# A change to a kernel

A Trainium2 kernel in Tile. Each change is traced through the code before it is run; then its result is given, and at the end why.

## The inputs

From the reference program:

~~~python
D_MODEL = 2048
BATCH = 1
SEQ = 256
DEPTH = 1
DEC_BATCH = 8
DEC_SEQ = 1
PAST_LEN = 2048
PAGE_SIZE = 128
D_MIX = 2 * D_MODEL
D_CONV_GRP = D_MIX // 4
D_SSM = D_MIX - D_CONV_GRP
HEAD_DIM = 64
N_SSM_HEADS = D_SSM // HEAD_DIM
N_SSM_GROUPS = 8
HEADS_PER_GROUP = N_SSM_HEADS // N_SSM_GROUPS
D_STATE = 128
SSM_CONV_W = 4
CONV_MOD_W = 31
CHUNK = 128
D_XBC = D_SSM + 2 * N_SSM_GROUPS * D_STATE
D_IN_PROJ = 2 * D_CONV_GRP + D_SSM + D_XBC + N_SSM_HEADS
D_FF = 5632
PLE_DIM = 256
EPS = 1e-6
kernel_name = "hymba_conformer_ssd_macaron_step"
~~~

The reference program's inputs, by name, type and shape:

~~~text
x_prompt: float32 [1, 256, 2048]
x_sample: float32 [8, 1, 2048]
state_conv_mod: float32 [1, 8, 30, 1024]
state_ssm_conv: float32 [1, 8, 3, 5120]
state_ssm: float32 [1, 8, 48, 64, 128]
p_prompt: float32 [1, 1, 256, 256]
p_sample: float32 [1, 8, 1, 256]
norm_ffn1_pre: float32 [1, 2048]
w_ffn1_gate: float32 [1, 2048, 5632]
w_ffn1_up: float32 [1, 2048, 5632]
w_ffn1_down: float32 [1, 5632, 2048]
norm_ffn1_post: float32 [1, 2048]
norm_mix_pre: float32 [1, 2048]
w_in: float32 [1, 2048, 10288]
conv_mod_w: float32 [1, 31, 1024]
conv_mod_b: float32 [1, 1024]
conv_mod_ln_g: float32 [1, 1024]
conv_mod_ln_b: float32 [1, 1024]
ssm_conv_w: float32 [1, 4, 5120]
ssm_conv_b: float32 [1, 5120]
dt_bias: float32 [1, 48]
a_log: float32 [1, 48]
d_skip: float32 [1, 48]
ssm_norm_g: float32 [1, 3072]
w_out: float32 [1, 4096, 2048]
norm_mix_post: float32 [1, 2048]
norm_ffn2_pre: float32 [1, 2048]
w_ffn2_gate: float32 [1, 2048, 5632]
w_ffn2_up: float32 [1, 2048, 5632]
w_ffn2_down: float32 [1, 5632, 2048]
norm_ffn2_post: float32 [1, 2048]
norm_ple_pre: float32 [1, 2048]
w_ple_gate: float32 [1, 2048, 2048]
w_ple_proj: float32 [1, 256, 2048]
norm_ple_post: float32 [1, 2048]
~~~

## The kernel

This version passes the check below.

~~~python
from collections import deque
from contextlib import ExitStack, nullcontext
import concourse.bass as bass
import concourse.tile as tile
from concourse import mybir
from concourse._compat import with_exitstack
from concourse.masks import make_identity
F32 = mybir.dt.float32
F32R = mybir.dt.float32r
AF = mybir.ActivationFunctionType
ALU = mybir.AluOpType
AX = mybir.AxisListType
LN_EXP = "natural_log_exp_and_others"
TABLES = {
    AF.Silu: "silu_and_others", AF.Sigmoid: "sigmoid_and_others", AF.Exp: LN_EXP, AF.Ln: LN_EXP,
}
P = 128
NP_ = 256
NS = 8
T = NP_ + NS
XSTRIDE = 576
DM = 2048
KD = DM // P
FF = 5632
KF = FF // P
CM = 8
GRP = 8
HPG = 6
NH = 48
KW = 31
EPS = 1e-6
MT_A, MT_B, MT_Z, MT_X, MT_BM, MT_CM, MT_DT = 0, 8, 16, 40, 64, 72, 80
FF_CHUNKS = [(0, 16), (16, 32), (32, 44)]
FIRST_FF, FIRST_PG = 7, 7
GLU_IN = (1, 2, 4, 6)
def _in_order():
    out = [("dt", MT_DT)]
    glu = 0
    def pair():
        nonlocal glu
        out.append(("gb", MT_B + glu))
        out.append(("ga", MT_A + glu))
        glu += 1
    for g in range(GRP):
        z = [("z", MT_Z + 3 * g + j) for j in range(3)]
        if g == 0:
            out.extend(z)
            out.append(("C", MT_CM))
        out.append(("B", MT_BM + g))
        out.append(("x", MT_X + 3 * g))
        if g in GLU_IN:
            pair()
        out.extend(("x", MT_X + 3 * g + j) for j in (1, 2))
        if g + 1 < GRP:
            out.append(("C", MT_CM + g + 1))
        if g:
            out.extend(z)
    while glu < CM:
        pair()
    return out
IN_ORDER = _in_order()
def _plan():
    plan = []
    k16 = list(range(KD))
    def ffn(i):
        gu = f"gu{i}"
        for q in range(8):
            plan.append((gu, k16[2 * q : 2 * q + 2], list(range(FIRST_FF))))
        for lo, hi in FF_CHUNKS:
            for m in range(max(2 * lo, FIRST_FF), 2 * hi):
                plan.append((gu, k16, [m]))
            for m in range(KD):
                plan.append((f"dn{i}", list(range(lo, hi)), [m]))
    ffn(1)
    for q in range(2):
        plan.append(("pp", [0, 1], list(range(8 * q, 8 * q + 8))))
    first = [m for _, m in IN_ORDER[:4]]
    for q in range(4):
        plan.append(("in", k16[4 * q : 4 * q + 4], first))
    for _, m in IN_ORDER[4:]:
        plan.append(("in", k16, [m]))
    for q in range(6):
        plan.append(("out", list(range(CM + 4 * q, CM + 4 * q + 4)), [0, 1, 2, 3]))
    for m in range(4, KD, 2):
        for q in range(3):
            plan.append(("out", list(range(CM + 8 * q, CM + 8 * q + 8)), [m, m + 1]))
    for m in range(0, KD, 2):
        plan.append(("out", list(range(CM)), [m, m + 1]))
    ffn(2)
    for q in range(8):
        plan.append(("pg", k16[2 * q : 2 * q + 2], list(range(FIRST_PG))))
    for m in range(FIRST_PG, KD):
        plan.append(("pg", k16, [m]))
    return plan
PLAN = _plan()
_COLS = {}
_off = 0
for _n, _w in (
    ("ffn1_pre", KD), ("ffn1_post", KD), ("mix_pre", KD), ("mix_post", KD),
    ("ffn2_pre", KD), ("ffn2_post", KD), ("ple_pre", KD), ("ple_post", KD),
    ("cmw", CM * KW), ("cmb", CM), ("lng", CM), ("lnb", CM),
    ("scw", 160), ("scb", 40), ("dsk", 24), ("sng", 24), ("dtb", 1), ("alog", 1),
):
    _COLS[_n] = (_off, _w)
    _off += _w
NV = _off
class Weights:
    AHEAD = 2
    def __init__(self, tc, pool, w):
        self.tc, self.pool, self.w = tc, pool, w
        self.at = 0
        self.done = []
    def load(self, between=()):
        tc, nc, i = self.tc, self.tc.nc, len(self.done)
        n = len(PLAN[i][1]) * len(PLAN[i][2])
        src = self.w[i, :, : n * P].rearrange("p (n c) -> p n c", n=n)
        tiles = []
        with nullcontext() if between else tc.high_priority(offset=1000):
            for a in range(0, n, 8):
                if a // 8 < len(between):
                    between[a // 8]()
                m = min(8, n - a)
                raw, hi, lo = (
                    self.pool.tile([P, 8, P], t, tag=tag, bufs=bufs, name=f"{tag}{i}_{a}")[:, :m, :]
                    for t, tag, bufs in ((F32, "wraw", 4), (F32R, "whi", 4), (F32R, "wlo", 4))
                )
                self.dma = nc.sync.dma_start(raw, src[:, a : a + m, :])
                self.hi = nc.scalar.copy(hi, raw).ins
                self.lo = nc.vector.tensor_tensor(out=lo, in0=raw, in1=hi.bitcast(F32), op=ALU.subtract).ins
                tiles += [(hi[:, k, :], lo[:, k, :]) for k in range(m)]
        self.done.append(tiles)
    def next(self):
        want = min(self.at + 1 + self.AHEAD, len(PLAN))
        while len(self.done) < want:
            self.load()
        tiles, self.done[self.at] = self.done[self.at], None
        self.at += 1
        return tiles
@with_exitstack
def kernel_body(ctx: ExitStack, tc: tile.TileContext, a: dict):
    nc = tc.nc
    PS = bass.MemoryType.PSUM
    cpool = ctx.enter_context(tc.tile_pool(name="cpool", bufs=1))
    xpool = ctx.enter_context(tc.tile_pool(name="xpool", bufs=32))
    wpool = ctx.enter_context(tc.tile_pool(name="wpool", bufs=4))
    apool = ctx.enter_context(tc.tile_pool(name="apool", bufs=1))
    actx = ctx.enter_context(ExitStack())
    ps = ctx.enter_context(tc.tile_pool(name="ps", bufs=3, space=PS))
    acc_ps = actx.enter_context(tc.tile_pool(name="acc_ps", bufs=5, space=PS))
    dram = ctx.enter_context(tc.tile_pool(name="dram", bufs=1, space=bass.MemoryType.DRAM))
    uid = [0]
    def nm(s):
        uid[0] += 1
        return f"{s}_{uid[0]}"
    def acc_tile():
        return acc_ps.tile([P, T], F32, tag="acc", bufs=5, name=nm("acc"))
    def ps_tile(shape):
        return ps.tile(shape, F32, tag="ps", bufs=3, name=nm("ps"))
    def tmp():
        return apool.tile([P, T], F32, tag="tmp", bufs=6, name=nm("tmp"))
    def act_tile():
        t = xpool.tile([P, XSTRIDE], F32R, tag="act", bufs=32, name=nm("act"))
        return t[:, : 2 * T].rearrange("p (i t) -> p i t", i=2)
    def ytile():
        return apool.tile([P, T], F32, tag="y", bufs=16, name=nm("y"))
    def h_tile():
        return apool.tile([P, 4, T], F32, tag="h", bufs=4, name=nm("h"))
    def rtile():
        return apool.tile([P, T], F32, tag="rr", bufs=3, name=nm("rr"))
    def V(name, i=0):
        o = _COLS[name][0] + i
        return vec[:, o : o + 1]
    def tt(out, in0, in1, op, eng=None):
        return (eng or nc.vector).tensor_tensor(out=out, in0=in0, in1=in1, op=op)
    def stt(out, in0, scalar, in1, op0, op1):
        return nc.vector.scalar_tensor_tensor(
            out=out, in0=in0, scalar=scalar, in1=in1, op0=op0, op1=op1
        )
    order = {"last": None, "set": None}
    def after(ins):
        if order["last"] is not None:
            tc.add_manual_dep(
                ins, order["last"].name,
                mybir.DependencyInfo(mybir.DependencyClass.NoSync, mybir.DependencyReason.DATA),
                reason="table order",
            )
        order["last"] = ins
    def table(name):
        if order["set"] != name:
            order["set"] = name
            after(nc.scalar.preload_act_table_set(name).ins)
    def act(out, in_, func, bias=0.0, scale=1.0):
        if func in TABLES:
            table(TABLES[func])
        i = nc.scalar.activation(out=out, in_=in_, func=func, bias=bias, scale=scale)
        if func in TABLES:
            after(i.ins)
        return i
    traced = [None]
    def mm3(acc, wt, x, first, last):
        hi, lo = wt
        nc.tensor.matmul(acc, hi, x[:, 0, :], start=first, stop=False)
        nc.tensor.matmul(acc, hi, x[:, 1, :], start=False, stop=False)
        traced[0] = nc.tensor.matmul(acc, lo, x[:, 0, :], start=False, stop=last).ins
        return traced[0]
    def split(x, gain=None):
        t = act_tile()
        if gain is None:
            nc.scalar.copy(t[:, 0, :], x)
            tt(t[:, 1, :], x, t[:, 0, :].bitcast(F32), ALU.subtract)
        else:
            act(t[:, 0, :], x, AF.Identity, scale=gain)
            stt(t[:, 1, :], x, gain, t[:, 0, :].bitcast(F32), ALU.mult, ALU.subtract)
        return t
    class SumSq:
        def __init__(self, n, tag="run", pool=None, direct=1, fast=False, eng=None, urgent=False):
            self.n, self.i, self.tag, self.pool = n, 0, tag, pool or apool
            self.eng, self.urgent = eng or nc.gpsimd, urgent
            self.direct, self.fast, self.parts = direct, fast, []
        def add(self, x):
            if self.i == 0:
                self.run = self.pool.tile([P, T], F32, tag=self.tag, bufs=1, name=nm("run"))
                act(self.run, x, AF.Square)
                self.parts.append(self.run)
                self.i = 1
            else:
                s = tmp()
                if self.i == self.n - 1 and self.fast:
                    tt(s, x, x, ALU.mult)
                else:
                    with tc.high_priority() if self.urgent and self.i == self.n - 1 else nullcontext():
                        act(s, x, AF.Square)
                self.add_plain(s)
        def add_plain(self, s):
            if self.i == 0:
                self.run = self.pool.tile([P, T], F32, tag=self.tag, bufs=1, name=nm("run"))
                nc.scalar.copy(self.run, s)
                self.parts.append(self.run)
            elif self.i < self.n - self.direct:
                tt(self.run, self.run, s, ALU.add, self.eng)
            else:
                self.parts.append(s)
            self.i += 1
        def total(self, behind=None):
            p = ps_tile([P, T])
            with tc.issue_after(behind) if behind is not None else nullcontext():
                for i, s in enumerate(self.parts):
                    nc.tensor.matmul(p, ones, s, start=i == 0, stop=i == len(self.parts) - 1)
            return p
    def rsqrt(out, x, bias=0.0, scale=1.0):
        act(out, x, AF.Ln, bias=bias, scale=scale)
        act(out, out, AF.Exp, scale=-0.5)
    def rms_scale(p, n):
        r = rtile()
        rsqrt(r, p, eps1, 1.0 / n)
        return r
    vec = cpool.tile([P, NV], F32, name="vec")
    ident = cpool.tile([P, P], F32, name="ident")
    make_identity(nc, ident)
    ones = cpool.tile([P, P], F32, name="ones")
    nc.gpsimd.memset(ones, 1.0)
    eps1 = cpool.tile([P, 1], F32, name="eps1")
    nc.gpsimd.memset(eps1, EPS)
    ws = Weights(tc, wpool, a["w"])
    h4 = [h_tile() for _ in range(4)]
    def H(k):
        return h4[k // 4][:, k % 4, :]
    bg = deque()
    def gemm_first(xs, kts, nunits, nm=4, late=None):
        accs = [ps_tile([P, T]) if m < nm - 5 else acc_tile() for m in range(nm)]
        n = 0
        per = len(kts) // nunits
        for _ in range(nunits):
            w = ws.next()
            for kk in range(per):
                for m in range(nm):
                    i = mm3(accs[m], w[nm * kk + m], xs[kts[n]], n == 0, n == len(kts) - 1)
                n += 1
                if late and n == len(kts) - 2:
                    late(i)
        return accs
    def gemm_one(xs, kts, nunits=1):
        acc = acc_tile()
        n = 0
        for _ in range(nunits):
            for wt in ws.next():
                mm3(acc, wt, xs[kts[n]], n == 0, n == len(kts) - 1)
                n += 1
        assert n == len(kts)
        return acc
    def ffn(xs, sq, done):
        r, eq = rtile(), rtile()
        def scale(behind):
            p = sq.total(behind)
            rsqrt(r, p, eps1, 1.0 / DM)
            nc.vector.tensor_scalar(
                out=eq, in0=p, scalar1=EPS / P, scalar2=EPS * EPS * DM / P, op0=ALU.mult, op1=ALU.add
            )
        mids = {}
        def gate(pg):
            g = tmp()
            tt(g, pg, r, ALU.mult)
            act(g, g, AF.Silu)
            return g
        def mid(f, g, pu):
            p = tmp()
            tt(p, g, pu, ALU.mult)
            mids[f] = split(p)
        accs = gemm_first(xs, k16, 8, FIRST_FF, scale)
        def column(m):
            return accs[m] if m < FIRST_FF else gemm_one(xs, k16)
        ys = [None] * KD
        for c, (lo, hi) in enumerate(FF_CHUNKS):
            for f in range(lo, hi):
                g = gate(column(2 * f))
                mid(f, g, column(2 * f + 1))
                if bg and f % 2 and f > 2:
                    bg.popleft()()
            for m in range(KD):
                acc = gemm_one(mids, list(range(lo, hi)))
                if bg and m % 8 == 4:
                    bg.popleft()()
                if c == 0:
                    ys[m] = ytile()
                    nc.scalar.copy(ys[m], acc)
                else:
                    with tc.high_priority() if m == KD - 1 else nullcontext():
                        tt(ys[m], ys[m], acc, ALU.add)
                if c == len(FF_CHUNKS) - 1:
                    done(m, ys[m])
            for f in range(lo, hi):
                del mids[f]
        return ys, eq
    def ffn_scale(ysq, eq):
        ysq.parts.insert(0, eq)
        rs = rtile()
        with tc.high_priority():
            rsqrt(rs, ysq.total(), scale=4.0 / DM)
        return rs
    def residual(k, y, rs, gain):
        t = tmp()
        stt(t, y, V(gain, k), rs, ALU.mult, ALU.mult)
        tt(H(k), H(k), t, ALU.add)
    k16 = list(range(KD))
    xs = []
    def load_x(k):
        if not k:
            nc.sync.dma_start(vec[:, :KD], a["vec"][:, :KD])
        nc.sync.dma_start(h4[k // 4][:, k % 4 : k % 4 + 2, :], a["x"][:, k : k + 2, :])
        xs.extend(split(H(i), V("ffn1_pre", i)) for i in (k, k + 1))
    for q in range(8):
        ws.load([lambda k=2 * q: load_x(k)])
    nc.sync.dma_start(vec[:, KD:], a["vec"][:, KD:])
    sq = SumSq(KD, eng=nc.vector)
    for k in range(KD):
        sq.add(H(k))
    shist = cpool.tile([P, 40, NS], F32, name="shist")
    vhist = cpool.tile([P, CM, NS], F32, name="vhist")
    ectx = ctx.enter_context(ExitStack())
    ep = ectx.enter_context(tc.tile_pool(name="early", bufs=1))
    def hist_ssm():
        sst = ep.tile([P, 3, 40, NS], F32, name="sst")
        with tc.issue_after(ws.dma.ins):
            nc.sync.dma_start(a["xold"], a["sst"][:, 1:])
            nc.sync.dma_start(sst, a["sst"])
        o = _COLS["scw"][0]
        scw = vec[:, o : o + 160].rearrange("p (c k) -> p c k", k=4)
        for k in range(3):
            tt(sst[:, k], sst[:, k], scw[:, :, k].unsqueeze(2).to_broadcast([P, 40, NS]), ALU.mult, nc.gpsimd)
        tt(shist, sst[:, 0], sst[:, 1], ALU.add, nc.gpsimd)
        tt(shist, shist, sst[:, 2], ALU.add, nc.gpsimd)
    def hist_mod():
        cst = ep.tile([P, KW - 1, CM, NS], F32, name="cst")
        with tc.issue_after(ws.dma.ins):
            nc.sync.dma_start(a["cold"], a["cst"][:, 1:])
            nc.sync.dma_start(cst, a["cst"])
        o = _COLS["cmw"][0]
        cmw = vec[:, o : o + CM * KW].rearrange("p (c k) -> p c k", k=KW)
        for k in range(KW - 1):
            tt(cst[:, k], cst[:, k], cmw[:, :, k].unsqueeze(2).to_broadcast([P, CM, NS]), ALU.mult, nc.gpsimd)
            if k:
                tt(cst[:, 0], cst[:, 0], cst[:, k], ALU.add, nc.gpsimd)
        nc.gpsimd.tensor_copy(vhist, cst[:, 0])
    bg.append(hist_ssm)
    bg.append(hist_mod)
    ysq, hy, yy = (SumSq(KD, f"run{i}", ep, urgent=not i) for i in range(3))
    def done1(m, y):
        ysq.add(y)
        if m == 1:
            table(LN_EXP)
        act(y, y, AF.Identity, scale=V("ffn1_post", m))
        t = ep.tile([P, T], F32, tag="hy", bufs=3, name=nm("hy"))
        tt(t, H(m), y, ALU.mult)
        hy.add_plain(t)
        yy.add(y)
    pacts = []
    def load_p():
        pt = act_tile().bitcast(F32)
        nc.sync.dma_start(pt, a["p"])
        pacts.extend(split(pt[:, k, :]) for k in range(2))
    ys, eq = ffn(xs, sq, done1)
    load_p()
    rs = ffn_scale(ysq, eq)
    q2 = tmp()
    tt(q2, yy.total(), rs, ALU.mult)
    stt(q2, hy.total(), 2.0, q2, ALU.mult, ALU.add)
    tt(q2, q2, rs, ALU.mult)
    stt(q2, eq, P / EPS, q2, ALU.mult, ALU.add)
    r = rtile()
    rsqrt(r, q2, scale=1.0 / DM)
    pproj = dram.tile([P, KD, T], F32, name="pproj")
    for q in range(2):
        w = ws.next()
        for m in range(8):
            acc = acc_tile()
            mm3(acc, w[m], pacts[0], True, False)
            mm3(acc, w[8 + m], pacts[1], False, True)
            if m % 2 == 0:
                t = act_tile().bitcast(F32)
            nc.scalar.copy(t[:, m % 2, :], acc)
            if m % 2:
                nc.sync.dma_start(pproj[:, 8 * q + m - 1 : 8 * q + m + 1, :], t)
    us = []
    for k in range(KD + 2):
        if k < KD:
            t = tmp()
            tt(t, ys[k], rs, ALU.mult, nc.gpsimd if k % 2 and k > 2 else nc.vector)
            tt(H(k), H(k), t, ALU.add, nc.gpsimd if k else nc.vector)
        if k >= 2:
            t = tmp()
            stt(t, H(k - 2), V("mix_pre", k - 2), r, ALU.mult, ALU.mult)
            us.append(split(t))
    ectx.close()
    hsave = dram.tile([P, KD, T], F32, name="hsave")
    for q in range(4):
        nc.sync.dma_start(hsave[:, 4 * q : 4 * q + 4, :], h4[q])
    mctx = ctx.enter_context(ExitStack())
    mp = mctx.enter_context(tc.tile_pool(name="mp", bufs=1))
    tri = mp.tile([P, P], F32, name="tri")
    nc.gpsimd.memset(tri, 1.0)
    nc.gpsimd.affine_select(
        out=tri, in_=tri, pattern=[[1, P]], compare_op=ALU.is_ge, fill=0.0, base=0, channel_multiplier=-1
    )
    tm = mp.tile([P, 2, 2, NH], F32, name="tm")
    acs = mp.tile([P, 2, NH], F32, name="acs")
    dte = mp.tile([P, 2, NH], F32, name="dte")
    cd = mp.tile([P, NH], F32, name="cd")
    dtp = mp.tile([P, 24, NS], F32, name="dtp")
    eap = cpool.tile([P, 24, NS], F32, name="eap")
    xds = cpool.tile([P, 24, NS], F32, name="xds")
    xos = {}
    d_dt = dram.tile([2, NH, NS], F32, name="d_dt")
    d_cs = dram.tile([NH, NP_], F32, name="d_cs")
    d_bc = dram.tile([GRP, 2, NS, P], F32, name="d_bc")
    def do_dt(acc):
        t3 = h_tile()
        xb, e, u = (t3[:NH, i, :] for i in range(3))
        act(xb, acc[:NH], AF.Identity, bias=V("dtb")[:NH])
        act(e, xb, AF.Abs)
        act(e, e, AF.Exp, scale=-1.0)
        nc.vector.tensor_scalar(out=u, in0=e, scalar1=1.0, scalar2=None, op0=ALU.add)
        ln = tmp()[:NH]
        act(ln, u, AF.Ln)
        nc.vector.tensor_scalar(out=u, in0=u, scalar1=-1.0, scalar2=1e-30, op0=ALU.add, op1=ALU.max)
        nc.vector.reciprocal(out=u, in_=u)
        stt(u, ln, 1e-30, u, ALU.max, ALU.mult)
        tt(u, u, e, ALU.mult)
        dt = e
        stt(dt, xb, 0.0, u, ALU.max, ALU.add)
        na = mp.tile([P, 1], F32, name="na")
        act(na[:NH], V("alog")[:NH], AF.Exp)
        dta = u
        nc.vector.tensor_scalar(
            out=dta, in0=dt, scalar1=na[:NH], scalar2=-1.0, op0=ALU.mult, op1=ALU.mult
        )
        nc.sync.dma_start(d_dt[0], dt[:, NP_:])
        return dt, dta
    def do_sums(dt, dta):
        pt = ps_tile([P, 2, 2, NH])
        for c in range(2):
            for i, s in ((0, dt), (1, dta)):
                nc.tensor.transpose(pt[:, c, i, :], s[:, P * c : P * c + P], ident[:NH, :NH])
        nc.scalar.copy(tm, pt)
        pf = ps_tile([P, 2, P])
        for c in range(2):
            nc.tensor.matmul(pf[:NH, c, :], tm[:, c, 1, :], tri, start=True, stop=True)
        cs = tmp()[:NH]
        nc.scalar.copy(cs[:, :NP_].rearrange("h (c l) -> h c l", c=2), pf[:NH])
        nc.sync.dma_start(d_cs, cs[:, :NP_])
        pc = ps_tile([P, 2, 2, NH])
        for c in range(2):
            nc.tensor.matmul(pc[:, 0, c, :], tri, tm[:, c, 1, :], start=True, stop=True)
            nc.tensor.matmul(pc[:, 1, c, :], ones, tm[:, c, 1, :], start=True, stop=True)
        nc.scalar.copy(acs, pc[:, 0])
        tt(dte, pc[:, 1], acs, ALU.subtract)
        nc.scalar.copy(cd, pc[:, 1, 1, :])
    def do_exps(dta):
        act(dte, dte, AF.Exp)
        act(cd, cd, AF.Exp)
        ed = mp.tile([P, NS], F32, name="ed")
        act(ed[:NH], dta[:, NP_:], AF.Exp)
        nc.sync.dma_start(d_dt[1], ed[:NH])
    def load_dt():
        for i, dst in ((0, dtp), (1, eap)):
            for q in range(2):
                nc.sync.dma_start(
                    dst[64 * q : 64 * q + 64],
                    d_dt[i].rearrange("(j q) b -> q j b", q=2)[q].partition_broadcast(64),
                )
    def xo_piece(i):
        g = i // 3 if i < 24 else (i - 24) % 8
        return g // 2, (i - 6 * (g // 2) if i < 24 else 6 + (i - 24) // 8 * 2 + g % 2)
    def xo_runs(q):
        return [((6 * q, 6), 0), ((24 + 2 * q, 2), 6), ((32 + 2 * q, 2), 8)]
    def do_conv(acc, i, out):
        q, e = xo_piece(i)
        if q not in xos:
            xos[q] = [mp.tile([P, 10, 3 + NS], F32, tag="xo", bufs=2, name=nm("xo")), 0]
        nc.scalar.copy(xos[q][0][:, e, :], acc[:, NP_ - 3 :])
        xos[q][1] += 1
        if xos[q][1] == 10:
            t = xos[q][0]
            for (lo, n), src in xo_runs(q):
                nc.sync.dma_start(a["xo"][:, lo : lo + n, :], t[:, src : src + n, :])
        act(out, acc, AF.Identity, bias=V("scb", i), scale=V("scw", 4 * i + 3))
        for d in range(1, 4):
            stt(out[:, d:NP_], acc[:, : NP_ - d], V("scw", 4 * i + 3 - d), out[:, d:NP_], ALU.mult, ALU.add)
        tt(out[:, NP_:], out[:, NP_:], shist[:, i, :], ALU.add)
        act(out, out, AF.Silu)
    outk = {}
    def keep(k, x):
        if k < CM + 16:
            outk[k] = split(x)
        else:
            outk[k] = x
    def out_tile(k):
        return tmp() if k < CM + 16 else ytile()
    vout = []
    def do_glu(i, pb, pa):
        if i < len(GLU_IN) + 2:
            v = apool.tile([P, T], F32, tag="v", bufs=2, name=nm("v"))
        else:
            v = yp.tile([P, T], F32, tag="v2", bufs=4, name=nm("v"))
        act(v, pb, AF.Exp, scale=-1.0)
        act(v, v, AF.Ln, bias=1.0)
        act(v, v, AF.Exp, scale=-1.0)
        tt(v, v, pa, ALU.mult)
        nc.sync.dma_start(a["vo"][i], v[:, NP_ - 30 :])
        o = ytile()
        vout.append(o)
        act(o, v, AF.Identity, bias=V("cmb", i), scale=V("cmw", i * KW + KW - 1))
        tt(o[:, NP_:], o[:, NP_:], vhist[:, i, :], ALU.add)
        for d in range(1, KW):
            bg.append(
                lambda d=d: stt(
                    o[:, d:NP_], v[:, : NP_ - d], V("cmw", i * KW + KW - 1 - d), o[:, d:NP_], ALU.mult, ALU.add
                )
            )
    def do_ln():
        sq = SumSq(CM, direct=0)
        for v in vout:
            sq.add_plain(v)
        p = sq.total()
        sq = SumSq(CM, direct=0)
        for v in vout:
            stt(v, p, -1.0 / (CM * P), v, ALU.mult, ALU.add)
            sq.add(v)
        r = rms_scale(sq.total(), CM * P)
        for i, v in enumerate(vout):
            tt(v, v, r, ALU.mult)
            act(v, v, AF.Silu, bias=V("lnb", i), scale=V("lng", i))
            outk[i] = split(v)
    sums = {}
    def load_sums(g):
        hs = slice(HPG * g, HPG * g + HPG)
        ab = [mp.tile([P, HPG, P], F32, tag="ab", bufs=2, name=nm("ab")) for _ in range(2)]
        for c, t in enumerate(ab):
            nc.sync.dma_start(t, d_cs[hs, P * c : P * c + P].partition_broadcast(P))
        ea = mp.tile([P, 3, P], F32, tag="ea", bufs=1, name=nm("ea"))
        for q in range(2):
            nc.sync.dma_start(
                ea[64 * q : 64 * q + 64],
                d_cs[hs, P:].rearrange("(j q) l -> q j l", q=2)[q].partition_broadcast(64),
            )
        sums[g] = ab, ea
    def decays(g):
        ab, ea = sums.pop(g)
        with tc.issue_after(ws.hi):
            for c, t in enumerate(ab):
                for h in range(HPG):
                    i = HPG * g + h
                    act(t[:, h, :], t[:, h, :], AF.Relu, bias=acs[:, c, i : i + 1], scale=-1.0)
                act(t, t, AF.Exp, scale=-1.0)
            act(ea, ea, AF.Exp)
        return ab, ea
    def to_memory(g, i, t):
        pr = ps_tile([P, P])
        nc.tensor.transpose(pr[:NS], t[:, NP_:], ident)
        rows = mp.tile([P, P], F32, tag="rows", bufs=1, name=nm("rows"))
        nc.scalar.copy(rows[:NS], pr[:NS])
        nc.sync.dma_start(d_bc[g, i], rows[:NS])
    cbcs, h0s, ychs = {}, {}, {}
    def load_cbc(g):
        cbcs[g] = mp.tile([P, NS, P], F32, tag="cbc", bufs=1, name=nm("cbc"))
        with tc.issue_after(ws.dma.ins):
            nc.sync.dma_start(cbcs[g], d_bc[g, 1].partition_broadcast(P))
    def load_state(g, j):
        h0s[g, j] = mp.tile([P, NS, P], F32, tag="h0", bufs=2, name=nm("h0"))
        with tc.issue_after(ws.dma.ins):
            nc.sync.dma_start(h0s[g, j], a["hst"][3 * g + j])
    def state_times_c(g, j):
        if not j:
            ychs[g] = mp.tile([P, 3, NS], F32, tag="ych", bufs=1, name=nm("ych"))
        h0 = h0s.pop((g, j))
        with tc.issue_after(ws.lo):
            tt(h0, h0, cbcs[g], ALU.mult)
            nc.vector.tensor_reduce(out=ychs[g][:, j, :], in_=h0, op=ALU.add, axis=AX.X)
    def decay_cb(bf, cf, ab):
        pcb = ps_tile([P, 2, P])
        for c in range(2):
            cols = slice(P * c, P * c + P)
            nc.tensor.matmul(pcb[:, c, :], bf[:, cols], cf[:, cols], start=True, stop=True)
        for c in range(2):
            cb = rtile()[:, :P]
            tt(cb, pcb[:, c, :], tri, ALU.mult)
            tt(ab[c], ab[c], cb.unsqueeze(1).to_broadcast([P, HPG, P]), ALU.mult)
    def ssd(g, bf, cf, xt, ab, ea):
        hs = slice(HPG * g, HPG * g + HPG)
        y = h_tile()[:, :3, :]
        xdt, btm = [], []
        for c in range(2):
            pt = ps_tile([P, 4, P])
            cols = slice(P * c, P * c + P)
            for j in range(3):
                nc.tensor.transpose(pt[:, j, :], xt[:, j, cols], ident)
            nc.tensor.transpose(pt[:, 3, :], bf[:, cols], ident)
            t = mp.tile([P, HPG, 64], F32, tag="xdt", bufs=2, name=nm("xdt"))
            tt(
                t, pt[:, :3, :].rearrange("p j (q d) -> p (j q) d", q=2),
                tm[:, c, 0, hs].unsqueeze(2).to_broadcast([P, HPG, 64]), ALU.mult,
            )
            xdt.append(t)
            b = rtile()[:, :P]
            nc.scalar.copy(b, pt[:, 3, :])
            btm.append(b)
        states = []
        for c in range(2):
            t = mp.tile([P, HPG, 64], F32, tag="xde", bufs=1, name=nm("xde"))
            tt(t, xdt[c], dte[:, c, hs].unsqueeze(2).to_broadcast([P, HPG, 64]), ALU.mult)
            pst = ps_tile([P, HPG, 64])
            nc.tensor.matmul(pst, btm[c], t, start=True, stop=True)
            s = mp.tile([P, HPG, 64], F32, tag="st", bufs=2, name=nm("st"))
            if c == 0:
                nc.scalar.copy(s, pst)
            else:
                tt(s, states[0], cd[:, hs].unsqueeze(2).to_broadcast([P, HPG, 64]), ALU.mult)
                tt(s, s, pst, ALU.add)
                nc.sync.dma_start(a["nsp"][g], s.rearrange("p h d -> p (h d)"))
            states.append(s)
        s0 = states[0].rearrange("p h d -> p (h d)")
        for j in range(3):
            pd = ps_tile([P, NP_])
            for c in range(2):
                for q in range(2):
                    nc.tensor.matmul(
                        pd[64 * q : 64 * q + 64, P * c : P * c + P],
                        xdt[c][:, 2 * j + q, :], ab[c][:, 2 * j + q, :], start=True, stop=True,
                    )
            stt(y[:, j, :NP_], xt[:, j, :NP_], V("dsk", 3 * g + j), pd, ALU.mult, ALU.add)
        po = ps_tile([P, 3, P])
        for j in range(3):
            nc.tensor.matmul(po[:, j, :], s0[:, P * j : P * j + P], cf[:, P:NP_], start=True, stop=True)
        tt(ea, ea, po, ALU.mult)
        tt(y[:, :, P:NP_], y[:, :, P:NP_], ea, ALU.add)
        return y
    def ssd_samples(g, bf, cf, xt, y):
        to_memory(g, 0, bf)
        js = slice(3 * g, 3 * g + 3)
        ych = ychs.pop(g)
        prod = mp.tile([P, NS], F32, tag="prod", bufs=1, name=nm("prod"))
        tt(prod, bf[:, NP_:], cf[:, NP_:], ALU.mult)
        pcs = ps_tile([P, NS])
        nc.tensor.matmul(pcs, ones, prod, start=True, stop=True)
        tt(xds[:, js, :], xt[:, :, NP_:], dtp[:, js, :], ALU.mult)
        tt(ych, ych, eap[:, js, :], ALU.mult)
        sy = mp.tile([P, 3, NS], F32, tag="sy", bufs=1, name=nm("sy"))
        tt(sy, xds[:, js, :], pcs.unsqueeze(1).to_broadcast([P, 3, NS]), ALU.mult)
        tt(ych, ych, sy, ALU.add)
        o = _COLS["dsk"][0] + 3 * g
        tt(sy, xt[:, :, NP_:], vec[:, o : o + 3].unsqueeze(2).to_broadcast([P, 3, NS]), ALU.mult)
        tt(y[:, :, NP_:], ych, sy, ALU.add)
    def gate_begin(g, y, zs):
        tt(y, y, zs, ALU.mult)
        sq = SumSq(3, direct=0, eng=nc.vector)
        for j in range(3):
            sq.add(y[:, j, :])
        return g, y, sq
    def gate_end(g, y, sq):
        t = tmp()
        rsqrt(t, sq.total(traced[0]), eps1, 1.0 / 384)
        for j in range(3):
            k = CM + 3 * g + j
            o = out_tile(k)
            stt(o, y[:, j, :], V("sng", 3 * g + j), t, ALU.mult, ALU.mult)
            keep(k, o)
    first = gemm_first(us, k16, 4)
    nglu = 0
    bcs, gated, summed = {}, [], []
    for n, (kind, m) in enumerate(IN_ORDER):
        acc = first[n] if n < 4 else gemm_one(us, k16)
        if kind == "dt":
            dt, dta = do_dt(acc)
        elif kind == "B":
            g = m - MT_BM
            bcs[g, 0] = mp.tile([P, T], F32, tag="b", bufs=2, name=nm("b"))
            do_conv(acc, m - MT_X, bcs[g, 0])
            if g:
                gated.append(gate_begin(g - 1, y, zs))
                load_sums(g)
                if g == 1:
                    load_cbc(1)
            else:
                do_sums(dt, dta)
                load_cbc(0)
            load_state(g, 0)
            load_state(g, 1)
        elif kind == "C":
            g = m - MT_CM
            bcs[g, 1] = mp.tile([P, T], F32, tag="c", bufs=2, name=nm("c"))
            do_conv(acc, m - MT_X, bcs[g, 1])
            to_memory(g, 1, bcs[g, 1])
            if 1 <= g <= 2:
                state_times_c(g - 1, 2)
                ssd_samples(g - 1, bcs[g - 1, 0], bcs[g - 1, 1], xt, y)
        elif kind == "x":
            g, j = divmod(m - MT_X, 3)
            if j == 0:
                xt = h_tile()[:, :3, :]
            if j == 1:
                if g == 0:
                    do_exps(dta)
                ab, ea = decays(g)
            do_conv(acc, m - MT_X, xt[:, j, :])
            late = 0 if g > 1 else 1
            if j >= late:
                state_times_c(g, j - late)
            if j == late:
                load_state(g, 2)
            if j == 0:
                if g:
                    gate_end(*gated.pop())
                else:
                    load_sums(0)
            if j == 1:
                decay_cb(bcs[g, 0], bcs[g, 1], ab)
                if g == 0:
                    load_dt()
            if j == 2:
                y = ssd(g, bcs[g, 0], bcs[g, 1], xt, ab, ea)
                if g > 1:
                    ssd_samples(g, bcs[g, 0], bcs[g, 1], xt, y)
        elif kind == "z":
            g, j = divmod(m - MT_Z, 3)
            if j == 0:
                zs = h_tile()[:, :3, :]
            act(zs[:, j, :], acc, AF.Silu)
            if j == 0 and 0 < g < GRP - 1:
                load_cbc(g + 1)
        elif kind == "gb":
            pb = acc
            if nglu == len(GLU_IN):
                gated.append(gate_begin(GRP - 1, y, zs))
        elif kind == "ga":
            do_glu(nglu, pb, acc)
            nglu += 1
            if nglu == len(GLU_IN) + 1:
                gate_end(*gated.pop())
                mctx.close()
                yctx = ctx.enter_context(ExitStack())
                yp = yctx.enter_context(tc.tile_pool(name="yp", bufs=1))
            if nglu == CM:
                bg.append(do_ln)
        for _ in range(4):
            if bg:
                bg.popleft()()
    for k in range(CM + 16, CM + 24):
        outk[k] = split(outk[k])
    ys = [None] * KD
    def out1(m, acc):
        ys[m] = ytile() if m < 8 else yp.tile([P, T], F32, tag="y2", bufs=8, name=nm("y2"))
        nc.scalar.copy(ys[m], acc)
        for _ in range(10):
            if bg:
                bg.popleft()()
    def gemm_pair(kts):
        accs = [acc_tile() for _ in range(2)]
        for u in range(0, len(kts), 8):
            w = ws.next()
            for m in range(2):
                for i in range(8):
                    mm3(accs[m], w[2 * i + m], outk[kts[u + i]], u + i == 0, u + i == len(kts) - 1)
        return accs
    accs = gemm_first(outk, list(range(CM, CM + 24)), 6, 4)
    for m in range(4):
        out1(m, accs[m])
    for m in range(4, KD, 2):
        accs = gemm_pair(list(range(CM, CM + 24)))
        out1(m, accs[0])
        out1(m + 1, accs[1])
    while bg:
        bg.popleft()()
    ysq = SumSq(KD, urgent=True)
    for m in range(0, KD, 2):
        accs = gemm_pair(list(range(CM)))
        if m < 8:
            h4[m // 2] = h_tile()
            with tc.issue_after(ws.dma.ins):
                nc.sync.dma_start(h4[m // 2], hsave[:, 2 * m : 2 * m + 4, :])
        for i in range(2):
            with tc.high_priority() if m + i == KD - 1 else nullcontext():
                tt(ys[m + i], ys[m + i], accs[i], ALU.add)
            ysq.add(ys[m + i])
        if m == 0:
            table(LN_EXP)
    def update_input(rs, post, pre):
        xs, sq = [], SumSq(KD, eng=nc.vector)
        for k in range(KD + 2):
            if k < KD:
                with tc.high_priority() if k < 2 else nullcontext():
                    residual(k, ys[k], rs, post)
                    xs.append(split(H(k), V(pre, k)))
            if k >= 2:
                sq.add(H(k - 2))
        return xs, sq
    with tc.high_priority():
        rs = rms_scale(ysq.total(), DM)
    xs, sq = update_input(rs, "mix_post", "ffn2_pre")
    yctx.close()
    uctx = ctx.enter_context(ExitStack())
    up = uctx.enter_context(tc.tile_pool(name="up", bufs=2))
    def update(j, bb):
        s = up.tile([P, NS, P], F32, tag="s", bufs=3, name=nm("s"))
        with tc.issue_after(ws.dma.ins):
            nc.sync.dma_start(s, a["hst"][j])
        tt(s, s, eap[:, j, :].unsqueeze(2).to_broadcast([P, NS, P]), ALU.mult, nc.gpsimd)
        for b in range(NS):
            stt(s[:, b, :], bb[:, b, :], xds[:, j, b : b + 1], s[:, b, :], ALU.mult, ALU.add)
        nc.sync.dma_start(a["nss"][j], s)
    bbs = {}
    def update_all(j):
        if j % 3 == 0:
            bbs[0] = up.tile([P, NS, P], F32, tag="bb", bufs=2, name=nm("bb"))
            with tc.issue_after(ws.dma.ins):
                nc.sync.dma_start(bbs[0], d_bc[j // 3, 0].partition_broadcast(P))
        update(j, bbs[0])
    for j in range(24):
        bg.append(lambda j=j: update_all(j))
    ysq = SumSq(KD, urgent=True)
    def done2(m, y):
        ysq.add(y)
        if m == 1:
            table(LN_EXP)
    ys, eq = ffn(xs, sq, done2)
    assert not bg
    uctx.close()
    rs = ffn_scale(ysq, eq)
    xs, sq = update_input(rs, "ffn2_post", "ple_pre")
    r = rtile()
    esq = SumSq(KD, fast=True)
    accs = gemm_first(
        xs, k16, 8, FIRST_PG, lambda behind: rsqrt(r, sq.total(behind), eps1, 1.0 / DM)
    )
    gp = ctx.enter_context(tc.tile_pool(name="gp", bufs=1))
    e4 = []
    for m in range(KD):
        if m % 4 == 0:
            e4.append(gp.tile([P, 4, T], F32, tag="e4", bufs=4, name=nm("e4")))
            with tc.issue_after(ws.dma.ins):
                nc.sync.dma_start(e4[-1], pproj[:, m : m + 4, :])
        e = e4[-1][:, m % 4, :]
        acc = accs[m] if m < FIRST_PG else gemm_one(xs, k16)
        t = tmp()
        tt(t, acc, r, ALU.mult)
        act(t, t, AF.Sigmoid)
        tt(e, e, t, ALU.mult)
        esq.add(e)
        act(e, e, AF.Identity, scale=V("ple_post", m))
    actx.close()
    tps = ctx.enter_context(tc.tile_pool(name="tps", bufs=1, space=PS))
    total = esq.total()
    sums = []
    for k in TAIL_TENSOR:
        p = tps.tile([P, T], F32, tag="sum", bufs=3, name=nm("sum"))
        tc.keep_in_program_order(nc.tensor.matmul(p, ident, H(k), start=True, stop=False))
        sums.append(p)
    rp = ps_tile([P, T])
    rs = rtile()
    act(rs, total, AF.Ln, bias=eps1, scale=1.0 / DM)
    act(rp, rs, AF.Exp, scale=-0.5)
    act(rs, rs, AF.Exp, scale=-0.5)
    def pair(t, k, n):
        return t[k // 4][:, k % 4 : k % 4 + n, :]
    def rows(r, n):
        return r.unsqueeze(1).to_broadcast([P, n, T])
    def store(k, n):
        nc.sync.dma_start(a["y"][:, k : k + n, :], pair(h4, k, n))
    for k, n in TAIL_GENERAL:
        e, h = pair(e4, k, n), pair(h4, k, n)
        tc.keep_in_program_order(tt(e, e, rows(rs, n), ALU.mult, nc.gpsimd))
        tc.keep_in_program_order(tt(h, h, e, ALU.add, nc.gpsimd))
        store(k, n)
    for k, n in TAIL_VECTOR:
        e, h = pair(e4, k, n), pair(h4, k, n)
        on_pe = [i for i in range(k, k + n) if i in TAIL_TENSOR]
        if on_pe:
            tc.keep_in_program_order(tt(e, e, rows(rp, n), ALU.mult))
            for i in on_pe:
                p = sums[TAIL_TENSOR.index(i)]
                nc.tensor.matmul(p, ident, pair(e4, i, 1)[:, 0, :], start=False, stop=True)
                nc.scalar.copy(H(i), p)
                store(i, 1)
            continue
        t = tps.tile([P, 2, 512], F32, tag="prod", bufs=1, name=nm("prod"))[:, :n, :T]
        tc.keep_in_program_order(tt(t, e, rows(rp, n), ALU.mult))
        tc.keep_in_program_order(tt(h, h, t, ALU.add))
        store(k, n)
TAIL_VECTOR = [(0, 2), (2, 1), (3, 1), (4, 2), (6, 2), (8, 2), (10, 2)]
TAIL_TENSOR = [0, 1, 2]
TAIL_GENERAL = [(12, 2), (14, 2)]
_OUTS = [
    ("y", (P, KD, T)),
    ("vo", (CM, P, KW - 1 + NS)),
    ("cold", (P, KW - 2, CM, NS)),
    ("xo", (P, 40, 3 + NS)),
    ("xold", (P, 2, 40, NS)),
    ("nsp", (GRP, P, HPG * 64)),
    ("nss", (24, P, NS, P)),
]
def _tiles(m):
    k, n = m.shape
    return m.reshape(k // P, P, n // P, P)
def _feat(v):
    return v.reshape(v.shape[0] // P, P, *v.shape[1:]).swapaxes(0, 1)
def layout(inp):
    import numpy as np
    f32 = np.float32
    g = {k: np.asarray(v)[0] for k, v in inp.items() if k not in ("x_prompt", "x_sample")}
    mats = {}
    for i in (1, 2):
        gu = np.stack([_tiles(g[f"w_ffn{i}_gate"]), _tiles(g[f"w_ffn{i}_up"])], axis=3)
        mats[f"gu{i}"] = gu.reshape(KD, P, 2 * KF, P)
        mats[f"dn{i}"] = _tiles(g[f"w_ffn{i}_down"])
    win = np.zeros((DM, 81 * P), f32)
    win[:, : 80 * P + NH] = g["w_in"]
    mats["in"] = _tiles(win)
    mats["out"] = _tiles(g["w_out"])
    mats["pp"] = _tiles(g["w_ple_proj"])
    mats["pg"] = _tiles(g["w_ple_gate"])
    w = np.zeros((len(PLAN), P, 16 * P), f32)
    for i, (name, kts, mts) in enumerate(PLAN):
        u = mats[name][kts][:, :, mts].transpose(1, 0, 2, 3)
        w[i, :, : u.shape[1] * u.shape[2] * P] = u.reshape(P, -1)
    xs = np.concatenate([np.asarray(inp["x_prompt"])[0], np.asarray(inp["x_sample"])[:, 0]], axis=0)
    ps = np.concatenate([g["p_prompt"][0], g["p_sample"][:, 0]], axis=0)
    vec = np.zeros((P, NV), f32)
    def put(name, v):
        o, n = _COLS[name]
        vec[: v.shape[0], o : o + n] = v.reshape(v.shape[0], n)
    for n in ("ffn1_pre", "ffn1_post", "mix_pre", "mix_post", "ffn2_pre", "ffn2_post", "ple_pre", "ple_post"):
        put(n, _feat(g[f"norm_{n}"]))
    put("cmw", _feat(g["conv_mod_w"].T))
    put("cmb", _feat(g["conv_mod_b"]))
    put("lng", _feat(g["conv_mod_ln_g"]))
    put("lnb", _feat(g["conv_mod_ln_b"]))
    put("scw", _feat(g["ssm_conv_w"].T))
    put("scb", _feat(g["ssm_conv_b"]))
    put("dsk", _feat(np.repeat(g["d_skip"], 64)))
    put("sng", _feat(g["ssm_norm_g"]))
    put("dtb", g["dt_bias"][:, None])
    put("alog", g["a_log"][:, None])
    st = g["state_ssm"]
    arrays = {
        "w": w,
        "x": _feat(xs.T),
        "p": _feat(ps.T),
        "vec": vec,
        "cst": g["state_conv_mod"].reshape(NS, KW - 1, CM, P).transpose(3, 1, 2, 0),
        "sst": g["state_ssm_conv"].reshape(NS, 3, 40, P).transpose(3, 1, 2, 0),
        "hst": st.reshape(NS, 24, P, P).transpose(1, 2, 0, 3),
    }
    return {k: np.ascontiguousarray(v) for k, v in arrays.items()}
def build(arrays):
    import concourse.bacc as bacc
    nc = bacc.Bacc("TRN2", target_bir_lowering=False, num_devices=1)
    aps = {}
    for name, v in arrays.items():
        aps[name] = nc.dram_tensor(f"in_{name}", v.shape, mybir.dt.from_np(v.dtype), kind="ExternalInput").ap()
    for name, shape in _OUTS:
        aps[name] = nc.dram_tensor(f"out_{name}", shape, F32, kind="ExternalOutput").ap()
    with tile.TileContext(nc, schedule_with_timeline_sim=True) as tc:
        kernel_body(tc, aps)
    return nc
def collect(o):
    import numpy as np
    y = o["y"].transpose(2, 1, 0).reshape(T, DM)
    vo = o["vo"].transpose(2, 0, 1).reshape(KW - 1 + NS, CM * P)
    cold = o["cold"].transpose(3, 1, 2, 0).reshape(NS, KW - 2, CM * P)
    xo = o["xo"].transpose(2, 1, 0).reshape(3 + NS, 40 * P)
    xold = o["xold"].transpose(3, 1, 2, 0).reshape(NS, 2, 40 * P)
    nsp = o["nsp"].reshape(GRP, P, HPG, 64).transpose(0, 2, 3, 1).reshape(NH, 64, P)
    nss = o["nss"].transpose(2, 0, 1, 3).reshape(NS, NH, 64, P)
    c = np.ascontiguousarray
    return (
        c(y[None, :NP_]),
        c(y[NP_:, None]),
        c(vo[None, None, : KW - 1]),
        c(xo[None, None, :3]),
        c(nsp[None, None]),
        c(np.concatenate([cold, vo[KW - 1 :, None]], axis=1)[None]),
        c(np.concatenate([xold, xo[3:, None]], axis=1)[None]),
        c(nss[None]),
    )
def kernel(**inputs):
    from concourse.bass_utils import run_bass_kernel_spmd
    arrays = layout(inputs)
    nc = build(arrays)
    r = run_bass_kernel_spmd(nc, [{f"in_{k}": v for k, v in arrays.items()}], core_ids=[0])
    return collect({n: r.results[0][f"out_{n}"] for n, _ in _OUTS})
~~~

## The check

Each version is built for the chip and then run in the instruction-level simulator with its race detector on. The run must end, and the outputs must be finite and agree with the reference within bounds. A version can fail by a data race, a semaphore race, a deadlock, NaN or inf, wrong values, a read of memory that it has not written, or a refusal by the build. The simulator fills memory that was never written with NaN and refuses most reads of bytes that still belong to an earlier tile. Tile gives a tile its slot at its first write; tiles of one tag take their slots in the order in which the code first writes them, while other ready work may be reordered; a deadlock over slots is found when the kernel is built. The race detector takes semaphore waits and drains, with what follows from them, as order. Queue order serves between TensorE's matmuls and transposes, except in the row-tile case below; on another engine it does not order a compute instruction's write after an earlier compute instruction's read, whatever the distance. It also counts as data races, when nothing orders them, two engines on one PSUM bank and 32-partition quadrant, reads included; two matmuls from different row tiles of one tiling mode into one bank and quadrant; and two Pool instructions in which different Q7 cores both read or both write the same 16 partitions, the cores being counted from each operand's start partition. A wait on an engine's compute instruction covers its earlier compute instructions. Most reads of SBUF or PSUM bytes last written under another tensor's name are refused, padding included.

## Change 1, to the kernel above

~~~diff
--- before.py
+++ after.py
@@ -31,10 +31,10 @@
 EPS = 1e-6
 MT_A, MT_B, MT_Z, MT_X, MT_BM, MT_CM, MT_DT = 0, 8, 16, 40, 64, 72, 80
 FF_CHUNKS = [(0, 16), (16, 32), (32, 44)]
-FIRST_FF, FIRST_PG = 7, 7
+FIRST_FF, FIRST_IN, FIRST_PG = 7, 8, 7
 GLU_IN = (1, 2, 4, 6)
 def _in_order():
-    out = [("dt", MT_DT)]
+    out = []
     glu = 0
     def pair():
         nonlocal glu
@@ -45,6 +45,7 @@
         z = [("z", MT_Z + 3 * g + j) for j in range(3)]
         if g == 0:
             out.extend(z)
+            out.append(("dt", MT_DT))
             out.append(("C", MT_CM))
         out.append(("B", MT_BM + g))
         out.append(("x", MT_X + 3 * g))
@@ -74,10 +75,10 @@
     ffn(1)
     for q in range(2):
         plan.append(("pp", [0, 1], list(range(8 * q, 8 * q + 8))))
-    first = [m for _, m in IN_ORDER[:4]]
-    for q in range(4):
-        plan.append(("in", k16[4 * q : 4 * q + 4], first))
-    for _, m in IN_ORDER[4:]:
+    first = [m for _, m in IN_ORDER[:FIRST_IN]]
+    for q in range(8):
+        plan.append(("in", k16[2 * q : 2 * q + 2], first))
+    for _, m in IN_ORDER[FIRST_IN:]:
         plan.append(("in", k16, [m]))
     for q in range(6):
         plan.append(("out", list(range(CM + 4 * q, CM + 4 * q + 4)), [0, 1, 2, 3]))
@@ -110,7 +111,7 @@
         self.tc, self.pool, self.w = tc, pool, w
         self.at = 0
         self.done = []
-    def load(self, between=()):
+    def load(self, between=(), keep=lambda ins: ins):
         tc, nc, i = self.tc, self.tc.nc, len(self.done)
         n = len(PLAN[i][1]) * len(PLAN[i][2])
         src = self.w[i, :, : n * P].rearrange("p (n c) -> p n c", n=n)
@@ -126,12 +127,14 @@
                 )
                 self.dma = nc.sync.dma_start(raw, src[:, a : a + m, :])
                 self.hi = nc.scalar.copy(hi, raw).ins
-                self.lo = nc.vector.tensor_tensor(out=lo, in0=raw, in1=hi.bitcast(F32), op=ALU.subtract).ins
+                self.lo = keep(
+                    nc.vector.tensor_tensor(out=lo, in0=raw, in1=hi.bitcast(F32), op=ALU.subtract)
+                ).ins
                 tiles += [(hi[:, k, :], lo[:, k, :]) for k in range(m)]
         self.done.append(tiles)
-    def next(self):
+    def next(self, fill=True):
         want = min(self.at + 1 + self.AHEAD, len(PLAN))
-        while len(self.done) < want:
+        while fill and len(self.done) < want:
             self.load()
         tiles, self.done[self.at] = self.done[self.at], None
         self.at += 1
@@ -203,11 +206,11 @@
         nc.tensor.matmul(acc, hi, x[:, 1, :], start=False, stop=False)
         traced[0] = nc.tensor.matmul(acc, lo, x[:, 0, :], start=False, stop=last).ins
         return traced[0]
-    def split(x, gain=None):
+    def split(x, gain=None, keep=lambda ins: ins):
         t = act_tile()
         if gain is None:
             nc.scalar.copy(t[:, 0, :], x)
-            tt(t[:, 1, :], x, t[:, 0, :].bitcast(F32), ALU.subtract)
+            keep(tt(t[:, 1, :], x, t[:, 0, :].bitcast(F32), ALU.subtract))
         else:
             act(t[:, 0, :], x, AF.Identity, scale=gain)
             stt(t[:, 1, :], x, gain, t[:, 0, :].bitcast(F32), ALU.mult, ALU.subtract)
@@ -267,7 +270,7 @@
         return h4[k // 4][:, k % 4, :]
     bg = deque()
     def gemm_first(xs, kts, nunits, nm=4, late=None):
-        accs = [ps_tile([P, T]) if m < nm - 5 else acc_tile() for m in range(nm)]
+        accs = [acc_tile() if m < 5 else ps_tile([P, T]) for m in range(nm)]
         n = 0
         per = len(kts) // nunits
         for _ in range(nunits):
@@ -401,35 +404,44 @@
     ys, eq = ffn(xs, sq, done1)
     load_p()
     rs = ffn_scale(ysq, eq)
-    q2 = tmp()
-    tt(q2, yy.total(), rs, ALU.mult)
-    stt(q2, hy.total(), 2.0, q2, ALU.mult, ALU.add)
-    tt(q2, q2, rs, ALU.mult)
-    stt(q2, eq, P / EPS, q2, ALU.mult, ALU.add)
-    r = rtile()
-    rsqrt(r, q2, scale=1.0 / DM)
+    keep_order = tc.keep_in_program_order
+    q2, r = tmp(), rtile()
+    with tc.high_priority():
+        pyy, phy = yy.total(), hy.total()
+        keep_order(tt(q2, pyy, rs, ALU.mult))
+        keep_order(stt(q2, phy, 2.0, q2, ALU.mult, ALU.add))
+        keep_order(tt(q2, q2, rs, ALU.mult))
+        keep_order(stt(q2, eq, P / EPS, q2, ALU.mult, ALU.add))
+        act(r, q2, AF.Ln, scale=1.0 / DM)
+        rdone = act(r, r, AF.Exp, scale=-0.5).ins
+    us = []
+    def update_h(k):
+        t = tmp()
+        keep_order(tt(t, ys[k], rs, ALU.mult))
+        keep_order(tt(H(k), H(k), t, ALU.add))
+    def make_u(k):
+        if k:
+            update_h(k)
+        t = tmp()
+        keep_order(stt(t, H(k), V("mix_pre", k), r, ALU.mult, ALU.mult))
+        us.append(split(t, keep=keep_order))
+    update_h(0)
+    with tc.issue_after(rdone):
+        ws.load([lambda: make_u(0), lambda: make_u(1)], keep_order)
     pproj = dram.tile([P, KD, T], F32, name="pproj")
     for q in range(2):
-        w = ws.next()
+        w = ws.next(fill=False)
         for m in range(8):
             acc = acc_tile()
             mm3(acc, w[m], pacts[0], True, False)
             mm3(acc, w[8 + m], pacts[1], False, True)
             if m % 2 == 0:
-                t = act_tile().bitcast(F32)
+                t = ep.tile([P, 2, T], F32, tag="pp", bufs=4, name=nm("pp"))
             nc.scalar.copy(t[:, m % 2, :], acc)
             if m % 2:
                 nc.sync.dma_start(pproj[:, 8 * q + m - 1 : 8 * q + m + 1, :], t)
-    us = []
-    for k in range(KD + 2):
-        if k < KD:
-            t = tmp()
-            tt(t, ys[k], rs, ALU.mult, nc.gpsimd if k % 2 and k > 2 else nc.vector)
-            tt(H(k), H(k), t, ALU.add, nc.gpsimd if k else nc.vector)
-        if k >= 2:
-            t = tmp()
-            stt(t, H(k - 2), V("mix_pre", k - 2), r, ALU.mult, ALU.mult)
-            us.append(split(t))
+    for q in range(1, 8):
+        ws.load([lambda k=2 * q: make_u(k), lambda k=2 * q + 1: make_u(k)], keep_order)
     ectx.close()
     hsave = dram.tile([P, KD, T], F32, name="hsave")
     for q in range(4):
@@ -703,11 +715,11 @@
             o = out_tile(k)
             stt(o, y[:, j, :], V("sng", 3 * g + j), t, ALU.mult, ALU.mult)
             keep(k, o)
-    first = gemm_first(us, k16, 4)
+    first = gemm_first(us, k16, 8, FIRST_IN)
     nglu = 0
     bcs, gated, summed = {}, [], []
     for n, (kind, m) in enumerate(IN_ORDER):
-        acc = first[n] if n < 4 else gemm_one(us, k16)
+        acc = first[n] if n < FIRST_IN else gemm_one(us, k16)
         if kind == "dt":
             dt, dta = do_dt(acc)
         elif kind == "B":
~~~

### Trace

1. The hunks, in the diff's order.
- `FIRST_IN = 8` is added, and `dt` moves behind the three z columns of g=0.
- The "in" part of the plan becomes 8 units of 2 k-tiles × 8 columns, then single columns.
- `Weights.load` gains `keep`, wrapped round the `lo` subtract. `next` gains `fill`, and `split` gains `keep`.
- `gemm_first` gives columns 0-4 to tag `acc` (5 banks) and later ones to `ps` (3 banks).
- The q2/r chain becomes high priority and kept. H updates and u tiles move into `make_u`, all on VectorE, interleaved with the loads of in0 to in7.
- The pproj staging moves from tag `act` to `ep` tag `pp`, [P, 2, T] × 4.
- The mixer's first GEMM takes 8 units and 8 columns.

2. Column order. `_in_order` now begins z0, z1, z2, dt, C0, B0, x0, x1, x2, C1. No GLU pair falls in g=0, so the first eight are z0 to x1. The consumer dispatches on `kind`, and `first[n] if n < FIRST_IN` matches. `dt` and `dta` are written at n=3 and first used at B0, n=5. The layout packs `mats[name][kts][:, :, mts]` k-major, giving 2·8 = 16 blocks, exactly the 16·P width. `w[nm * kk + m]` is `w[8kk+m]` with per = 16//8 = 2. Indices agree.

3. Load bookkeeping. Let the pp units be F and F+1. The last FFN `next` has at = F-1 and want = F+2, so both pp units are traced. The explicit load then takes F+2 = in0. Its n is 16, so a = 0, 8 and both `between` entries run: u0 and u1. The two `next(fill=False)` calls consume F and F+1. The loop q=1..7 loads in1 to in7 and makes u2 to u15. In `gemm_first`, in0 wants F+5 of F+10, already met; in5 wants F+10, met; in6 wants F+11 and traces the first single column. No unit is skipped or doubled.

4. Could the kept VectorE order deadlock on `whi`/`wlo` slots? Each 16-block unit takes 2 of 4 slots. pp0 and pp1 fill them, so in0's `lo` waits for the pp0 matmuls, which are traced later. Those need `pacts`, made by un-kept splits in `load_p`, an `acc` bank freed by an un-kept ScalarE copy, and a `pp` slot. None needs a kept instruction behind in0's `lo`. Middle trip: in2's `lo` waits for the in0 matmuls, which need u0 and u1, both earlier in the kept chain, and eight banks. in7 needs in5 released, which needs u10 and u11, kept before it. No cycle closes.

5. Does `issue_after(rdone)` make one? It adds edges to ScalarE instructions in the block only: in0's `hi` copies and the copies of u0 and u1. `rdone` needs q2, from `pyy`, `phy`, `rs` and `eq`, none of which uses pp or in0. The pp copies lie outside the block. One way only.

6. Tags in the r chain. `rr` has 3: FFN r, eq, rs. The new r is the fourth and takes the dead FFN r's slot; eq is read last in the q2 `stt`. `tmp` has 6; the tails of ysq and yy are freed by their totals, which need no later tmp. Each `make_u` takes two, freed by its own instructions. `ps` carries the three totals, freed by ScalarE and VectorE reads.

7. Arithmetic of `make_u`. `update_h(0)` runs first; `make_u(0)` skips the update and every other k does it once. `hy` has read old H(k) through `tt(t, H(m), y, ...)`, traced earlier, so Tile orders the write after it. hsave is traced after all updates. The values match the old ones.

8. Act tags: `pt`, two pacts and 16 u are 19 of 32, after the last chunk's 12 mids drain. The pproj staging no longer needs this tag.

9. Space. `pp` adds 4·2112 = 8448 B. The early pool was 3840+7680+3·1056+3·1056 = 17856 B, now 26304 B. `mp`, opened on the same base after `ectx.close()`, holds about 36.5 KB and already fits, more than 10 KB larger. All `pp` tiles are traced before the close.

10. PSUM in `gemm_first`. For 7 columns: 5 acc, 2 ps, plus `sq.total` as the third ps. Column 0's gate needs that total, which has its bank. For 4 columns: all acc. Each tile is its own bank, so no accumulation group loses its bits.

11. For 8 columns B0, x0 and x1 hold all three ps banks. C0's `to_memory` asks for a fourth ps tile before B0 is evacuated in code. Does that hang? B0's bank is freed by `nc.scalar.copy(xos...)`, the Identity `act` and three `stt`. Identity is not in `TABLES`, so the table chain does not hold it, and its output `b` has free slots. These can be scheduled ahead of the transpose; first writes within a tag must keep order, but these write other tags. Next `do_sums` asks for pt, pf, pc. x0's reads need only `xt`, third h tile after zs and t3, with hsave freeing four slots. `pr` and the earlier tiles also recycle. The later Exp in `decays` needs `acs`, but x1's bank readers do not depend on it. It closes.

12. `h` order: zs, t3, xt, y is four. t3 dies after `do_exps` and the `d_dt` store, before xt of g=1 must have a slot. `decays` waits on the `hi` of the second unit after in7, whose slots come from in7's matmuls; those wait on nothing in `decays`.

13. Operands: H updates moved from GpSimd to VectorE, SBUF fp32, legal. `keep(...).ins` needs `keep_in_program_order` to return its instruction; its definition is not printed, and the earlier uses discard the value. That stays open.

14. Weighing. No race, unwritten read or slot cycle was found. The riskiest new access is C0's transpose into a ps bank while B0, x0 and x1 hold all three; B0's un-chained `act(out, acc, AF.Identity, ...)` and `stt` reads close it. The remaining doubt is the return value in step 13. The forecast is a pass.

Verdict before the run: it passes the check (chance of passing: 79 in 100).

### Result

The version passed the check.

## Why change 1 passed

A near version deadlocked:

~~~text
DeadlockException: Deadlock detected!
Tile wraw141_0_9230 (needed by I-9233, InstDMACopy from kernel.py::128) is waiting for a slot of tag 'wraw' of pool 'wpool' (bufs=4); all of that tag's slots are held by wraw139_0_9029, wraw139_8_9043, wraw140_0_9202, wraw140_8_9216.
Tile acc_396_9095 (needed by I-9096, InstMatmult from kernel.py::205) is waiting for a slot of tag 'acc' of pool 'acc_ps' (bufs=5); all of that tag's slots are held by acc_388_9050, acc_390_9059, acc_391_9068, acc_393_9077, acc_394_9086.
[cut]
~~~

From that version to this one:

~~~diff
--- before.py
+++ after.py
@@ -437,5 +437,5 @@
             mm3(acc, w[8 + m], pacts[1], False, True)
             if m % 2 == 0:
-                t = act_tile().bitcast(F32)
+                t = ep.tile([P, 2, T], F32, tag="pp", bufs=4, name=nm("pp"))
             nc.scalar.copy(t[:, m % 2, :], acc)
             if m % 2:
~~~

The fragile place is the pproj staging tile, written between the first u tiles and the later ones. The two pp units fill all 4 `whi` and `wlo` slots, so in0's first kept `lo` needs all eight columns of pp0's first half-tile finished. Only 5 `acc` banks exist, so column 5 needs `nc.scalar.copy(t[:, m % 2, :], acc)` to run.

In the near version that `t` had tag `act`, and u1's tile comes before it in code. Tiles of one tag are first written in code order, so the copy waited for u1. `make_u(1)` is kept on VectorE behind in0's first `lo`, which closed a cycle.

The message fits. Recounting the plan, ffn(1) has 137 units, so in0 is 139: `wraw139_*` and `wraw140_*` are held and `wraw141_0_9230` waits. `acc_388`, `390`, `391`, `393`, `394` are five undrained columns and `acc_396_9095` is the sixth. The numbers skipped fit staging tiles named between them. The message names the slots; the link through u1 is read from the code.

Here `ep.tile([P, 2, T], F32, tag="pp", bufs=4, ...)` has its own order. Its four slots are freed by DMAs, and the copies wait for nothing kept at or behind in0's first `lo`. The deciding rule is the stated tag order, with the code's kept chain. The near version gave no program.

On a chip. No chip run of this version is shown, and a pass in the simulator leaves that open.

The trace in hindsight. The forecast was right. Step 4 decided it: it found that in0's `lo` waits for pp0's matmuls and that these need an `acc` copy and a `pp` slot, none behind a kept instruction. It never asked what the old `act` tag would have done; step 8 only counted its slots, and step 14 put the main risk at C0's transpose instead.

Step 1 is loose in "all on VectorE": `split` still writes the first half of each u tile with `nc.scalar.copy`, as step 5 says. Step 6 is false in "Each `make_u` takes two": `make_u(0)` skips `update_h` through `if k:` and takes one `tmp`.

Step 13 rested on the unprinted `keep_in_program_order`; the build's success settles that it returns something with `.ins`. The pass also settles that the ps order in step 11 closes.

To carry over. When instructions are pinned in program order and weight loads move ahead of the GEMM that frees their slots, check every tile on the path that drains that GEMM's banks. If it shares a tag with a tile whose first write sits behind the pinned load, tag order can close a cycle even with free slots.
